# A change to a kernel

A Trainium2 kernel in raw Bass. Each change is traced through the code before it is run; then its result is given, and at the end why.

## The inputs

From the reference program:

~~~python
D_MODEL = 1024
BATCH = 1
SEQ = 2048
DEPTH = 2
GRID_W = 64
CTX_LEN = 256
EPS = 1e-6
GDN_QK_HEADS = 8
GDN_V_HEADS = 16
GDN_HEAD_DIM = 128
GDN_QK_W = GDN_QK_HEADS * GDN_HEAD_DIM
GDN_V_W = GDN_V_HEADS * GDN_HEAD_DIM
GDN_QKV_W = 2 * GDN_QK_W + GDN_V_W
GDN_IN_W = GDN_QKV_W + GDN_V_W + 4 * GDN_V_HEADS
GDN_CHUNK = 64
LRU_W = D_MODEL
LRU_BLOCKS = 4
LRU_BS = LRU_W // LRU_BLOCKS
RG_C = 8.0
CONV_W = 4
CONV_LEFT = 2
N_GDN = (DEPTH + 1) // 2
N_LRU = DEPTH // 2
kernel_name = "hybrid_gdn_rglru_prefix_dit"
~~~

The reference program's inputs, by name, type and shape:

~~~text
x: float32 [1, 2048, 1024]
c: float32 [1, 1024]
ctx: float32 [1, 256, 1024]
c_ctx: float32 [1024]
mod_w: float32 [2, 1024, 3072]
mod_b: float32 [2, 3072]
norm_g: float32 [2, 1024]
gdn_w_in: float32 [1, 1024, 6208]
gdn_conv: float32 [1, 4, 4096]
gdn_a_log: float32 [1, 2, 16]
gdn_dt_bias: float32 [1, 2, 16]
gdn_norm_g: float32 [1, 128]
gdn_w_out: float32 [1, 2048, 1024]
lru_w_in: float32 [1, 1024, 2048]
lru_conv_w: float32 [1, 4, 1024]
lru_conv_b: float32 [1, 1024]
lru_w_r: float32 [1, 2, 4, 256, 256]
lru_b_r: float32 [1, 2, 1024]
lru_w_i: float32 [1, 2, 4, 256, 256]
lru_b_i: float32 [1, 2, 1024]
lru_lambda: float32 [1, 2, 1024]
lru_w_out: float32 [1, 1024, 1024]
final_g: float32 [1024]
~~~

## The kernel

This version passes the check below. Parts that the changes do not touch are left out, as marked.

~~~python
from contextlib import ExitStack
import numpy as np
import concourse.bass as bass
from concourse import mybir
F32 = mybir.dt.float32
F32R = mybir.dt.float32r
F16 = mybir.dt.float16
ACT = mybir.ActivationFunctionType
ALU = mybir.AluOpType
AX = mybir.AxisListType
P = 128
D = 1024
KT = D // P
CTX = 256
SEQ = 2048
GRID_W = 64
ROWS = SEQ // GRID_W
TOK = CTX + SEQ
# ... lines 19 to 22 left out
NV = 16
HD = 128
BLKS = [(0, CTX)] + [(CTX + 512 * i, 512) for i in range(SEQ // 512)]
NB = len(BLKS)
# ... lines 27 to 29 left out
LB = 4
# ... lines 31 to 33 left out
    def sem(name):
        T["sems"].append(nc.alloc_semaphore(name))
        return T["sems"][-1]
# ... lines 37 to 41 left out
def modulation_coefs(dve, T, m, layer, vec, n):
    coef = T["coef"]
    mm = m.rearrange("p (x k) w -> p x w k", x=3)
# ... lines 45 to 51 left out
def phase_modulation(nc, sem, T, io):
    MT = 3 * KT
    NB512 = 3 * D // 512
    T["held"], T["mod_w"], T["sems"] = ExitStack(), io["mod_w"], []
    sem = head_semaphores(nc, T)
# ... lines 57 to 59 left out
    with ExitStack() as ctx:
        sb = lambda n, s, d=F32: ctx.enter_context(nc.sbuf_tensor(n, s, d))
# ... lines 62 to 64 left out
        row = sb("mod_row", [2, 3 * D])
# ... lines 66 to 110 left out
def phase_norm(nc, sem, T, layer, src, hi, lo, col_major):
    n = f"norm{layer}_"
    if layer == 0:
        sem = head_semaphores(nc, T)
    COLS = P // ROWS
    PARTS = COLS if col_major else 1
    HALF = 3 * D // 2
    XB, HB = 3, 3
    ROWS1 = {2 * k + 1: k for k in range(KT)} if layer == 0 else {}
    with ExitStack() as ctx:
        sb = lambda x, s, d=F32: ctx.enter_context(nc.sbuf_tensor(n + x, s, d))
# ... lines 122 to 127 left out
        if ROWS1:
            w1 = [sb(f"w1_{i}", [P, HALF]) for i in range(2)]
            row, MT = w1[0][0:2], HALF // P
# ... lines 131 to 138 left out
        def rows_of(i):
            if not col_major:
                return [(slice(0, P), src[i * P:(i + 1) * P, :])]
            parts = [slice(c * ROWS, (c + 1) * ROWS) for c in range(COLS)]
# ... lines 143 to 151 left out
        with nc.Block() as block:
# ... lines 153 to 216 left out
            def _(pe):
                def turn(i):
# ... lines 219 to 234 left out
def phase_gates(nc, sem, T, io, dram, hi, lo):
    sem = head_semaphores(nc, T)
# ... lines 237 to 239 left out
    MT, HALF = 3 * KT, 3 * D // 2
    ROWS1 = ((0,), (1, 2), (3, 4), (5, 6), (7,))
    with ExitStack() as ctx:
        sb = lambda x, s, d=F32: ctx.enter_context(nc.sbuf_tensor("gate_" + x, s, d))
# ... lines 244 to 266 left out
        row = cgT[0:2, 0:HALF]
# ... lines 268 to 390 left out
                dve.tensor_tensor(g[:], g[:], y[:], ALU.add).then_inc(s["sp"], 1)
# ... lines 392 to 406 left out
                    dve.tensor_copy(cgT[:, c0 * P:c0 * P + m], tp[:, (n % 2) * 512:(n % 2) * 512 + m]).then_inc(s["row"], 1)
# ... lines 408 to 414 left out
PAD_L, PAD_R = 2, 1
RAW = TOK + 2 * (PAD_L + PAD_R)
CONV = RAW - PAD_L - PAD_R
LAT0 = CTX + PAD_L + PAD_R
def known(eng, x):
    return x if isinstance(x, int) else eng.snap(x)
def settle(eng, sem):
    eng.sem_inc(sem, 1)
class Projection:
    def __init__(self, nc, sem, ctx, T, name, w, hi, lo, bases, strides):
        self.ones = T["ones"]
        self.w, self.hi, self.lo, self.bases, self.strides = w, hi, lo, bases, strides
        self.T = len(bases)
        assert self.T % 2 == 0
        sb = lambda x, s, d=F32: ctx.enter_context(nc.sbuf_tensor(name + x, s, d))
# ... lines 430 to 434 left out
        self.s_whi, self.s_split, self.s_mm, self.s_ev = (sem(name + x) for x in ("whi", "split", "mm", "evacuated"))
    def load(self, sp, h, j, first):
# ... lines 437 to 440 left out
        src = self.w.rearrange("(k p) n -> p k n", p=P)[:, :, bass.ds(col, P)]
# ... lines 442 to 453 left out
    def products(self, pe, h, j, blk, first):
        t = h * self.T + j
        b = j % 2
        at, n = BLKS[blk]
# ... lines 458 to 468 left out
def raw_row(raw, blk):
    at, n = BLKS[blk]
    at += PAD_L if blk == 0 else 2 * PAD_L + PAD_R
    return raw[:, at:at + n]
def sequences(row):
    return row[:, 0:CTX], row[:, LAT0:LAT0 + SEQ]
def phase_project_gdn(nc, sem, T, io, dram, hi, lo):
    Q, Z0, K, Z1, V0, V1 = range(6)
    KINDS = ["q", "z", "k", "z", "v", "v"]
# ... lines 478 to 480 left out
    NT = len(KINDS)
    TRB = 4
    with ExitStack() as ctx:
        sb = lambda x, s, d=F32: ctx.enter_context(nc.sbuf_tensor("pj_" + x, s, d))
        pr = Projection(nc, sem, ctx, T, "pj_", io["gdn_w_in"][0], hi, lo, bases, strides)
        raw = sb("raw", [P, RAW])
        acc = sb("acc", [P, CONV])
        act_row = sb("row", [P, TOK])
# ... lines 489 to 506 left out
        with nc.Block() as block:
            @block.sync
            def _(sp):
                sp.dma_start(conv_w[:], io["gdn_conv"]).then_inc(s["const"], 16)
                def store_z(h, j):
# ... lines 512 to 514 left out
                    dst = dram["z"].rearrange("c p n t -> p n c t")[:, bass.ds(head, 1)].rearrange("p o c t -> p (o c) t")
                    for part, src in zip((dst[:, 0:CCH], dst[:, CCH:NCH]), (raw[:, PAD_L:PAD_L + CTX], raw[:, LAT0 + PAD_L:LAT0 + PAD_L + SEQ])):
                        sp.dma_start(part, src.rearrange("p (c t) -> p c t", t=P)).then_inc(s["z_out"], 16)
                def store_fm(h, j):
# ... lines 519 to 521 left out
                    dst = dram["fm"][bass.ds(h0, 1)].rearrange("h c p m t -> p (h c) m t")[:, :, 1 if j == Q else 0]
                    sp.dma_start(dst, act_row[:].rearrange("p (c t) -> p c t", t=P)).then_inc(s["fm_out"], 16)
                def store_tm(h, use, m):
# ... lines 525 to 527 left out
                    dst = dram["tm"][bass.ds(h0, 1)].rearrange("h c p m t -> p (h c) m t")[:, :, m]
# ... lines 529 to 567 left out
            def _(pe):
# ... lines 569 to 578 left out
                def turn(h, j, use):
# ... lines 580 to 688 left out
            def _(dve):
# ... lines 690 to 697 left out
                def conv(h, j, first):
# ... lines 699 to 706 left out
                    tap = lambda m: conv_w[:, m, bass.ds(f, 1)]
                    dve.tensor_scalar(acc[:], raw[:, 0:CONV], tap(0), None, ALU.mult).then_inc(s["conv0"], 1)
# ... lines 709 to 719 left out
def phase_delta_core(nc, sem, T, io, dram):
    T["held"].close()
    NI = NSTEP // 2
# ... lines 723 to 726 left out
    with ExitStack() as ctx:
        sb = lambda x, s, d=F32: ctx.enter_context(nc.sbuf_tensor("dc_" + x, s, d))
        four = lambda x, s, d=F32: [[sb(f"{x}{q}{p}", s, d) for p in range(2)] for q in range(2)]
        two = lambda x, s, d=F32: [sb(f"{x}{p}", s, d) for p in range(2)]
# ... lines 731 to 764 left out
        half = lambda t, c: t[:, c, :]
# ... lines 766 to 771 left out
        def all_cols(t, l, of_r):
            s = 1 << l
            at, step = (s, 2 * P - s) if of_r else (0, 2 * P + s)
# ... lines 775 to 778 left out
        def sweep(body):
            def run(eng):
                at = lambda i: body(i, i % 2, i + 3 < NI, -2 <= i < NI - 2, -1 <= i < NI - 1, i >= 0)
# ... lines 782 to 789 left out
        def wait(eng, sem, value, most=None):
# ... lines 791 to 796 left out
        with nc.Block() as block:
            @block.sync
            def _(sp):
# ... lines 800 to 809 left out
                def load_row(m, n, p):
                    q, row = n % 2, m * 2 + p
# ... lines 812 to 817 left out
                def load_fm(m, n, p):
                    q, row = n % 2, m * 2 + p
# ... lines 820 to 823 left out
                def load_rec(m, n, p):
                    q, row = n % 2, m * 2 + p
# ... lines 826 to 834 left out
                def store(m, n, p):
                    row = m * 2 + p
                    wait(sp, s_ob[p], m * NCH + n + 1)
                    for dr in range(2):
                        dst = dram["o"][dr, chunk(dr, n)].rearrange("p (q h) t -> p q h t", h=2)[:, bass.ds(row, 1)]
                        sp.dma_start(dst.rearrange("p o h t -> p (o h) t"), ob[p][:, dr]).then_inc(s_out[p], 16)
# ... lines 841 to 1134 left out
            def _(dve):
# ... lines 1136 to 1165 left out
                def level(j, l, p):
                    dve.wait_ge(pY[p], j * U + 1 + l)
                    dve.tensor_tensor(all_cols(Y[l - 1][p], l, True), split4(quart(bY[p]), l),
                                      split4(pick[:, l - 1].rearrange("p c t -> p (c t)"), l), ALU.mult).then_inc(eY[p], 1)
# ... lines 1170 to 1172 left out
                def newton(j, p):
                    dve.wait_ge(pX[p], j * U + U)
                    dve.scalar_tensor_tensor(flat(YN[p]), flat(bX[p]), -1.0, id16[:], ALU.mult, ALU.add).then_inc(eX[p], 1)
# ... lines 1176 to 1184 left out
                def faded_v(i, q, p):
                    dve.wait_ge(p_v[p], i + 1)
                    wait(dve, p_up[p], i)
                    dve.tensor_tensor(vs[p][:], bV[:], tok(gr[q][p], Q_ELG), ALU.mult).then_inc(s_vs[p], 1)
                def state(i, q, p):
# ... lines 1190 to 1192 left out
                    dve.tensor_tensor(S[1 - q][p][:], bZ[:], Sd[p][:], ALU.add).then_inc(s_S[p], 1)
# ... lines 1194 to 1223 left out
def pipeline(eng, count, *steps):
    def turn(i, j=None):
# ... lines 1226 to 1245 left out
def raw_under(nc, ctx, name, shape):
    at = -(-nc.sbuf_base // 32) * 32
    ctx.enter_context(nc.sbuf_tensor(name + "_room", shape, F32))
    raw = nc.alloc_sbuf_tensor_at(name + "_raw", shape, F32, offset=at)
    return raw, nc.alloc_sbuf_tensor_at(name, shape, F32R, offset=at)
def load_weights(sp, rows, raw, src, w_load):
    for k in rows:
        sp.dma_start(raw[:, k, :], src[k * P:(k + 1) * P, :]).then_inc(w_load[k], 16)
def weights_high(act, rows, raw, whi, s_hi, w_load):
    for k in rows:
        act.wait_ge(w_load[k], 16)
        act.activation(whi[:, k, :], raw[:, k, :], ACT.Copy).then_inc(s_hi, 1)
def weights_low(eng, rows, own, raw, whi, wlo, s_hi, s_lo):
    for k in rows:
        if k % 2 == own:
            eng.wait_ge(s_hi, k + 1)
            eng.tensor_tensor(wlo[:, k, :], raw[:, k, :], whi[:, k, :].bitcast(F32), ALU.subtract).then_inc(s_lo[own], 1)
# ... lines 1263 to 1265 left out
        for half, bank in enumerate(banks):
# ... lines 1267 to 1270 left out
def phase_output_gdn(nc, sem, T, io, dram):
    with ExitStack() as ctx:
        sb = lambda x, s, d=F32: ctx.enter_context(nc.sbuf_tensor("og_" + x, s, d))
        two = lambda x, s, d=F32: [sb(f"{x}{j}", s, d) for j in range(2)]
        whi = sb("whi", [P, NV, D], F32R)
        raw, wlo = raw_under(nc, ctx, "og_wlo", [P, NV, D])
        EARLY, LATE = range(4), range(4, NV)
        gate = sb("gate", [P, 2, D])
        of, ob = sb("of", [P, NV, P]), sb("ob", [P, NV, P])
        z = sb("z", [P, NV, P])
        hi, lo = two("hi", [P, NV, P], F32R), two("lo", [P, NV, P], F32R)
# ... lines 1282 to 1291 left out
        w_lo, load_o, load_x, stored = ([sem(f"og_{x}{j}") for j in range(2)]
                                                for x in ("w_lo", "load_o", "load_x", "stored"))
        with nc.Block() as block:
            @block.sync
            def _(sp):
                def loads_o(i, j, w, first):
# ... lines 1298 to 1303 left out
                    for d, buf in enumerate((of, ob)):
                        sp.dma_start(buf[:], dram["o"][d, bass.ds(c, 1)].rearrange("o p n t -> (o p) n t")).then_inc(load_o[j], 16)
                def load_zp(i, j, w, first):
                    c = known(sp, i * 1 + 0)
                    if not is_first(i):
                        sp.wait_ge(s["lo"], i)
                        settle(sp, s["turn"])
                    sp.dma_start(z[:], dram["z"][bass.ds(c, 1)].rearrange("o p n t -> (o p) n t")).then_inc(s["load_z"], 16)
                def store(i, j, w, first):
                    c = known(sp, i * 1 + 0)
                    sp.wait_ge(s["final"], i + 1)
                    settle(sp, s["turn"])
                    sp.dma_start(dram["tokens1"][bass.ds(c * P, P), :], xt[j][:]).then_inc(stored[j], 16)
                def load_res(i, j, w, first):
                    c = known(sp, i * 1 + 0)
                    if not first:
                        sp.wait_ge(stored[j], (i - j) * 8)
                        settle(sp, s["turn"])
                    sp.dma_start(xt[j][:], io["tokens"][bass.ds(c * P, P), :]).then_inc(load_x[j], 16)
# ... lines 1323 to 1327 left out
                for j in range(2):
                    sp.wait_ge(stored[j], 8 * NCH)
# ... lines 1330 to 1340 left out
            def _(act):
# ... lines 1342 to 1347 left out
                def high(i, j, w, first):
# ... lines 1349 to 1351 left out
                    act.activation(hi[j][:], z[:], ACT.Copy).then_inc(s["hi"], 1)
                def norms(i, j, w, first):
                    act.wait_ge(s["add"], i + 1)
# ... lines 1355 to 1359 left out
            def _(pe):
                for w in range(2):
                    gate_rows(pe, T["coef"], 0, w, T["ident"], yp[w], s["gate"])
                pe.wait_ge(s["gate_read"], 2)
                def turn(i, j, w, first):
# ... lines 1365 to 1370 left out
                def products(i, j, w, first):
                    pe.wait_ge(s["lo"], i + 1)
                    if not first:
                        pe.wait_ge(s["gated"], i - 1)
                    if is_first(i):
                        row_products(pe, NV, yp[j], hi[j], lo[j], whi, wlo, w_lo).then_inc(s["y"], 1)
                        return
                    for half in range(2):
                        m = 0
                        for l, r in ((hi, whi), (hi, wlo), (lo, whi)):
                            for k in range(NV):
                                t = pe.matmul(yp[j][half][:], l[j][:, k, :], r[:, k, half * 512:(half + 1) * 512],
# ... lines 1383 to 1385 left out
                pipeline(pe, NCH, (0, turn), (-1, products))
            @block.vector
            def _(dve):
                for w in range(2):
                    dve.wait_ge(s["gate"], w + 1)
                    for half in range(2):
                        t = dve.tensor_copy(gate[:, w, half * 512:(half + 1) * 512], yp[w][half][:])
                    t.then_inc(s["gate_read"], 1)
                def early(i, j, w, first):
                    if is_first(i):
                        weights_low(dve, EARLY, 1, raw, whi, wlo, s["w_hi"], w_lo)
                def late(i, j, w, first):
                    if is_first(i):
                        weights_low(dve, LATE, 1, raw, whi, wlo, s["w_hi"], w_lo)
                def turned(i, j, w, first):
# ... lines 1401 to 1404 left out
                    for b in range(4):
                        v = z[:, 4 * b:4 * b + 4].rearrange("p a t -> p (a t)")
                        t = dve.scalar_tensor_tensor(v, tp[b][:], zg[:], v, ALU.mult, ALU.mult)
                    t.then_inc(s["oT"], 1)
                def add(i, j, w, first):
                    dve.wait_ge(load_o[j], (i - j) * 16 + 32)
                    dve.tensor_tensor(of[:], of[:], ob[:], ALU.add).then_inc(s["add"], 1)
                def low(i, j, w, first):
                    dve.wait_ge(s["hi"], i + 1)
                    if not first:
                        dve.wait_ge(s["y"], i - 1)
                    dve.tensor_tensor(lo[j][:], z[:], hi[j][:].bitcast(F32), ALU.subtract).then_inc(s["lo"], 1)
# ... lines 1417 to 1423 left out
                def residual(i, j, w, first):
                    dve.wait_ge(s["y"], i + 1)
                    if not is_first(i):
                        dve.wait_ge(s["final"], i)
                    for half in range(2):
                        h = slice(half * 512, (half + 1) * 512)
                        t = dve.tensor_tensor(y[:, h], yp[j][half][:], gate[:, w, h], ALU.mult)
                    t.then_inc(s["gated"], 1)
                    dve.wait_ge(s["gated"], i + 1)
                    dve.wait_ge(load_x[j], (i - j) * 8 + 16)
                    dve.tensor_tensor(xt[j][:], xt[j][:], y[:], ALU.add).then_inc(s["final"], 1)
                pipeline(dve, NCH, (0, turned), (1, add), (0, low), (0, late), (1, norms), (1, early), (-1, residual))
def phase_project_lru(nc, sem, T, io, dram, hi, lo):
    with ExitStack() as ctx:
# ... lines 1438 to 1449 stand in the diff
            with eng.Fori(1, KT) as h:
                for j in range(NT):
                    stage(h, j, False)
        with nc.Block() as block:
            @block.sync
            def _(sp):
                sp.dma_start(cw[:], io["lru_conv_w"]).then_inc(s["const"], 16)
# ... lines 1457 to 1471 stand in the diff
                    for j in range(NT):
# ... lines 1473 to 1480 stand in the diff
            @block.tensor
            def _(pe):
                def stage(h, j, first):
                    for blk in range(NB):
                        pr.products(pe, h, j, blk, first and j == 0)
                sweep(pe, stage)
            @block.scalar
            def _(act):
                act.wait_ge(s["pads"], 2)
                def stage(h, j, first):
# ... lines 1491 to 1499 stand in the diff
                for j in range(NT):
# ... lines 1501 to 1519 stand in the diff
    NU = 2 * S2 * LB
    WIDE = [(g, CTX + 1024 * n) for g in range(2) for n in range(2)]
    FILL = [WIDE[0:1], WIDE[1:2], [(0, 0), (1, 0)], WIDE[2:3], WIDE[3:4]]
    PER = len(FILL)
    RING = 4
    XR = 3
    with ExitStack() as ctx:
        sb = lambda x, s, d=F32: ctx.enter_context(nc.sbuf_tensor("sc_" + x, s, d))
        two = lambda x, s, d=F32: [sb(f"{x}{j}", s, d) for j in range(2)]
# ... lines 1529 to 1535 stand in the diff
        br, bi = sb("br", [P, 2, KT]), sb("bi", [P, 2, KT])
# ... lines 1537 to 1559 stand in the diff
                def w_loads(b):
                    if b >= 2:
                        sp.wait_ge(s["ev"], 4 * (b - 1) * PER)
                    for d in range(2):
                        for g, w in enumerate(("lru_w_r", "lru_w_i")):
                            sp.dma_start(w_raw[b % 2][:, d, g], io[w][d][b].rearrange("(k p) n -> p k n", p=P)).then_inc(load_w[b % 2], 16)
# ... lines 1566 to 1573 stand in the diff
                    sp.dma_start(gate[:], dram["gate1"][k][:, CTX:TOK]).then_inc(s["gate_load"], 16)
# ... lines 1575 to 1590 stand in the diff
                    if b + 1 < LB:
                        x_load(2 * b + 3)
                    mixed_store(2 * b)
                    gate_load(2 * b + 1)
                mixed_store(KT - 1)
                sp.wait_ge(s["stored"], 16 * KT)
            @block.tensor
            def _(pe):
# ... lines 1599 to 1605 stand in the diff
                            pe.wait_ge(s["ev"], i - RING + 1)
                        for c, g, at, w in pieces(parts):
                            m = 0
                            for l, r in ((whi, xhi), (whi, xlo), (wlo, xhi)):
                                for k in range(2):
                                    q = pe.matmul(bank[i % RING][:, c:c + w], l[b % 2][:, d, g, k, t * P:(t + 1) * P],
                                                  r[b % 2][:, k, at:at + w], start=(m == 0), stop=(m == 5))
                                    m += 1
                        q.then_inc(s["mm"], 1)
            @block.scalar
            def _(act):
# ... lines 1617 to 1628 stand in the diff
                act.activation(tl[:], tl[:], ACT.Exp, scale=-1.0).then_inc(s["le"], 1)
                act.wait_ge(s["le"], 1)
                act.activation(tl[:], tl[:], ACT.Ln, bias=1.0).then_inc(s["ln"], 1)
                act.wait_ge(s["rates"], 1)
                for u, b, t, d in units:
                    at_row = slice(2 * b + t, 2 * b + t + 1)
                    for n, parts in enumerate(FILL):
                        if n == 0 and u >= 2:
                            act.wait_ge(s["scan"], u - 1)
                        if n == 2 and u >= 3:
                            act.wait_ge(s["mix"], (u - 3) // 2 + 1) if u % 2 else act.wait_ge(s["sum"], (u - 4) // 2 + 1)
                        act.wait_ge(s["mm"], u * PER + n + 1)
                        w = CTX if len(parts) == 2 else 1024
                        for c, (g, at) in enumerate(parts):
                            q = act.activation((I[u % 3] if g else A[d])[:, at:at + w], bank[(u * PER + n) % RING][:, c * w:(c + 1) * w],
                                               ACT.Sigmoid, bias=(bi if g else br)[:, d, at_row])
                        q.then_inc(s["ev"], 1)
                    act.wait_ge(s["ev"], (u + 1) * PER)
                    act.activation(Tn[d][:], A[d][:], ACT.Tanh, scale=c4[:, d, at_row]).then_inc(s["tanh"], 1)
# ... lines 1648 to 1670 stand in the diff
                dve.tensor_tensor(lam[:], lam[:], tl[:], ALU.add).then_inc(s["lq"], 1)
                dve.wait_ge(s["lq"], 1)
                dve.tensor_scalar(c4[:], lam[:], 0.5 * RG_C, None, ALU.mult)
                dve.tensor_scalar(nc8[:], lam[:], -RG_C, None, ALU.mult).then_inc(s["rates"], 1)
                def mix(k):
                    even, odd = I[2 * k % 3], I[(2 * k + 1) % 3]
                    dve.tensor_tensor(even[:, CTX:TOK], even[:, CTX:TOK], odd[:, CTX:TOK], ALU.add).then_inc(s["sum"], 1)
                    dve.wait_ge(s["sum"], k + 1)
                    dve.wait_ge(s["gate_load"], 16 * (k + 1))
                    dve.tensor_tensor(gate[:], even[:, CTX:TOK], gate[:], ALU.mult).then_inc(s["mix"], 1)
# ... lines 1681 to 1695 stand in the diff
                    dve.wait_ge(s["b"], u + 1)
                    turn = lambda v: v if d == 0 else v[:, ::-1]
                    edge = CTX - 1 if d == 0 else 0
                    for sl, start, done in ((slice(0, CTX), 0.0, "ctx_scan"), (slice(CTX, TOK), H[:, edge:edge + 1], "scan")):
                        dve.tensor_tensor_scan(turn(H[:, sl]), turn(A[d][:, sl]), turn(H[:, sl]), start,
                                               ALU.mult, ALU.add).then_inc(s[done], 1)
                        dve.wait_ge(s[done], u + 1)
                    if d:
                        mix(u // 2)
def phase_output_lru(nc, sem, T, io, dram, out):
    NTL = SEQ // P
    COLS = P // ROWS
    with ExitStack() as ctx:
        sb = lambda x, s, d=F32: ctx.enter_context(nc.sbuf_tensor("ol_" + x, s, d))
        two = lambda x, s, d=F32: [sb(f"{x}{j}", s, d) for j in range(2)]
        raw = sb("w32", [P, KT, D])
        whi, wlo = sb("whi", [P, KT, D], F32R), sb("wlo", [P, KT, D], F32R)
        gate, fg = sb("gate", [P, D]), sb("final_g", [P, D])
        mx, xt, y = two("mix", [P, KT, P]), two("x", [P, D]), two("y", [P, D])
        hi, lo = two("hi", [P, KT, P], F32R), two("lo", [P, KT, P], F32R)
        ss, rs = two("ss", [P, 1]), two("rs", [P, 1])
        yp = [[ctx.enter_context(nc.psum_tensor(f"ol_y{j}{i}", [P, 512], F32)) for i in range(2)] for j in range(2)]
        gp = [ctx.enter_context(nc.psum_tensor(f"ol_g{i}", [P, 512], F32)) for i in range(2)]
        names = ("const", "w_hi", "gate", "gate_read", "hi", "lo", "y", "gated", "res", "sum", "root", "recip", "final", "turn")
        s = {q: sem("ol_" + q) for q in names}
        w_load = [sem(f"ol_w_load{k}") for k in range(KT)]
        w_lo, load_m, load_x, stored = ([sem(f"ol_{x}{j}") for j in range(2)] for x in ("w_lo", "load_m", "load_x", "stored"))
        with nc.Block() as block:
            @block.sync
            def _(sp):
                def weights(i, j, w, first):
                    if is_first(i):
                        load_weights(sp, range(KT), raw, io["lru_w_out"], w_load)
                        sp.dma_start(fg[:], io["final_g"].partition_broadcast(P)).then_inc(s["const"], 16)
                def load_mix(i, j, w, first):
                    at = known(sp, i * P)
                    if not first:
                        sp.wait_ge(s["lo"], i - 1)
                        settle(sp, s["turn"])
                    sp.dma_start(mx[j][:], dram["mixed"].rearrange("k p t -> p k t")[:, :, bass.ds(at, P)]).then_inc(load_m[j], 16)
                columns = lambda t: t.rearrange("(r c) d -> c r d", c=GRID_W)
                def load_res(i, j, w, first):
                    at = known(sp, i * COLS)
                    if not first:
                        sp.wait_ge(s["final"], i - 1)
                        settle(sp, s["turn"])
                    src = columns(dram["tokens1"][CTX:TOK, :])[bass.ds(at, COLS)]
                    for c in range(COLS):
                        sp.dma_start(xt[j][c * ROWS:(c + 1) * ROWS, :], src[c]).then_inc(load_x[j], 16)
                def store(i, j, w, first):
                    at = known(sp, i * COLS)
                    sp.wait_ge(s["final"], i + 1)
                    settle(sp, s["turn"])
                    dst = columns(out)[bass.ds(at, COLS)]
                    for c in range(COLS):
                        sp.dma_start(dst[c], y[j][c * ROWS:(c + 1) * ROWS, :]).then_inc(stored[j], 16)
                pipeline(sp, NTL, (2, load_mix), (2, weights), (-1, store), (1, load_res))
                for j in range(2):
                    sp.wait_ge(stored[j], 8 * NTL * COLS)
            @block.gpsimd
            def _(pool):
                def weights(i, j, w, first):
                    if is_first(i):
                        weights_low(pool, range(KT), 0, raw, whi, wlo, s["w_hi"], w_lo)
                def low(i, j, w, first):
                    pool.wait_ge(s["hi"], i + 1)
                    if not first:
                        pool.wait_ge(s["y"], i - 1)
                    pool.tensor_tensor(lo[j][:], mx[j][:], hi[j][:].bitcast(F32), ALU.subtract).then_inc(s["lo"], 1)
                pipeline(pool, NTL, (1, low), (1, weights))
            @block.scalar
            def _(act):
                def weights(i, j, w, first):
                    if is_first(i):
                        weights_high(act, range(KT), raw, whi, s["w_hi"], w_load)
                def high(i, j, w, first):
# ... lines 1772 to 1774 left out
                    act.activation(hi[j][:], mx[j][:], ACT.Copy).then_inc(s["hi"], 1)
# ... lines 1776 to 1782 left out
            def _(pe):
                gate_rows(pe, T["coef"], 1, 0, T["ident"], gp, s["gate"])
                def products(i, j, w, first):
                    pe.wait_ge(s["lo"], i + 1)
                    if is_first(i):
                        pe.wait_ge(s["gate_read"], 1)
                        row_products(pe, KT, yp[j], hi[j], lo[j], whi, wlo, w_lo).then_inc(s["y"], 1)
# ... lines 1790 to 1802 left out
            def _(dve):
                dve.wait_ge(s["gate"], 1)
# ... lines 1805 to 1809 left out
                dve.wait_ge(s["const"], 16)
                def residual(i, j, w, first):
                    dve.wait_ge(s["y"], i + 1)
                    if not first:
                        dve.wait_ge(stored[j], (i - j) * 8 * COLS)
                    for half in range(2):
                        h = slice(half * 512, (half + 1) * 512)
                        t = dve.tensor_tensor(y[j][:, h], yp[j][half][:], gate[:, h], ALU.mult)
                    t.then_inc(s["gated"], 1)
                    dve.wait_ge(s["gated"], i + 1)
                    dve.wait_ge(load_x[j], (i - j) * 8 * COLS + 16 * COLS)
                    dve.tensor_tensor(xt[j][:], xt[j][:], y[j][:], ALU.add).then_inc(s["res"], 1)
                def final(i, j, w, first):
# ... lines 1823 to 1825 left out
                    dve.scalar_tensor_tensor(y[j][:], xt[j][:], rs[j][:], fg[:], ALU.mult, ALU.mult).then_inc(s["final"], 1)
                pipeline(dve, NTL, (0, residual), (-1, final))
def build(nc, io, dram, out):
    with ExitStack() as ctx:
        taken = []
        def sem(name):
            taken.append(nc.alloc_semaphore(name))
            return taken[-1]
# ... lines 1834 to 1837 left out
        T = {
            "ident": ctx.enter_context(nc.sbuf_tensor("ident", [P, P], F32)),
            "ones": ctx.enter_context(nc.sbuf_tensor("ones", [P, P], F32)),
            "coef": ctx.enter_context(nc.sbuf_tensor("coef", [P, 2, 3, 2, KT], F32)),
            "eps": ctx.enter_context(nc.sbuf_tensor("eps_col", [P, 1], F32)),
        }
        phase_modulation(nc, sem, T, io)
        with ExitStack() as c2:
            hi = c2.enter_context(nc.sbuf_tensor("h0_hi", [P, KT, TOK], F32R))
            lo = c2.enter_context(nc.sbuf_tensor("h0_lo", [P, KT, TOK], F32R))
            phase_norm(nc, sem, T, 0, io["tokens"], hi, lo, False)
            phase_gates(nc, sem, T, io, dram, hi, lo)
            phase_project_gdn(nc, sem, T, io, dram, hi, lo)
        phase_delta_core(nc, sem, T, io, dram)
        reuse_semaphores()
        phase_output_gdn(nc, sem, T, io, dram)
        with ExitStack() as c2:
            hi = c2.enter_context(nc.sbuf_tensor("h1_hi", [P, KT, TOK], F32R))
            lo = c2.enter_context(nc.sbuf_tensor("h1_lo", [P, KT, TOK], F32R))
            phase_norm(nc, sem, T, 1, dram["tokens1"], hi, lo, True)
            phase_project_lru(nc, sem, T, io, dram, hi, lo)
        phase_scan(nc, sem, T, io, dram)
        phase_output_lru(nc, sem, T, io, dram, out)
def kernel(**inputs):
# ... lines 1862 to 1881 left out
        "lru_w_in": a["lru_w_in"], "lru_conv_w": cols(a["lru_conv_w"][0]), "lru_conv_b": cols(a["lru_conv_b"][0]),
        "lru_w_r": a["lru_w_r"][0], "lru_b_r": cols(a["lru_b_r"][0]), "lru_w_i": a["lru_w_i"][0],
        "lru_b_i": cols(a["lru_b_i"][0]), "lru_lambda": cols(a["lru_lambda"][0]), "lru_w_out": a["lru_w_out"][0],
        "ident": np.eye(P, dtype=np.float32), "ident16": np.tile(np.eye(P, dtype=np.float16), (1, 4)),
        "tri": np.stack([i <= j, i >= j], 1).astype(np.float32),
        "incl": np.stack([i <= j, i >= j], 1).astype(np.float32),
        "strict": np.stack([i > j, i < j], 1).astype(np.float32),
        "levels": lev,
    }
    io = {k: nc.dram_tensor("in_" + k, v.shape, mybir.dt.from_np(v.dtype), kind="ExternalInput").ap()
          for k, v in arrays.items()}
    scratch = {
# ... lines 1894 to 1900 stand in the diff
    build(nc, io, dram, out)
    r = run_bass_kernel_spmd(nc, [{"in_" + k: v for k, v in arrays.items()}], core_ids=[0])
    return r.results[0]["out"].reshape(1, SEQ, D)
~~~

## The check

Each version is built for the chip and then run in the instruction-level simulator with its race detector on. The run must end, and the outputs must be finite and agree with the reference within bounds. A version can fail by a data race, a semaphore race, a deadlock, NaN or inf, wrong values, a read of memory that it has not written, or a refusal by the build. The simulator fills memory that was never written with NaN and refuses most reads of bytes that still belong to an earlier tile.

## Change 1, to the kernel above

~~~diff
--- before.py
+++ after.py
@@ -1438,12 +1438,14 @@
         sb = lambda x, s, d=F32: ctx.enter_context(nc.sbuf_tensor("pl_" + x, s, d))
         NT = 2
         pr = Projection(nc, sem, ctx, T, "pl_", io["lru_w_in"][0], hi, lo, [0, D], [P, P])
-        raw = [sb(f"raw{j}", [P, RAW]) for j in range(2)]
-        acc = [sb(f"acc{j}", [P, CONV]) for j in range(2)]
+        raw0, xlo = raw_under(nc, ctx, "pl_xlo", [P, RAW])
+        raw = [raw0, sb("raw1", [P, RAW])]
+        acc, xhi = sb("acc", [P, CONV]), sb("xhi", [P, CONV], F32R)
         cw, cb = sb("conv_w", [P, 4, KT]), sb("conv_b", [P, KT])
-        names = ("const", "pads", "conv0", "conv1", "conv2", "ready0", "ready1", "turn")
+        names = ("const", "pads", "conv0", "conv1", "conv2", "ready", "x_hi", "x_lo", "turn", "stored_xc", "stored_hi", "stored_lo",
+                 "stored_gate")
         s = {q: sem("pl_" + q) for q in names}
-        stored = [sem(f"pl_stored{j}") for j in range(2)]
+        in_raw = lambda row: (row[:, PAD_L:PAD_L + CTX], row[:, LAT0 + PAD_L:LAT0 + PAD_L + SEQ])
         def sweep(eng, stage):
             for j in range(NT):
                 stage(0, j, True)
@@ -1457,15 +1459,26 @@
                 sp.dma_start(cb[:], io["lru_conv_b"]).then_inc(s["const"], 16)
                 for j in range(NT):
                     pr.load(sp, 0, j, True)
+                def store(row, name, parts):
+                    dst = dram[name][bass.ds(row, 1)].rearrange("o p t -> (o p) t")
+                    for d, src in zip((dst[:, 0:CTX], dst[:, CTX:TOK]), parts):
+                        sp.dma_start(d, src).then_inc(s["stored_" + {"gate1": "gate", "xhi": "hi", "xlo": "lo"}.get(name, name)], 16)
                 def stage(h, j, more):
                     if more:
                         pr.load(sp, h + 1, j, False)
                     row = known(sp, h * 1 + 0)
-                    sp.wait_ge(s[f"ready{j}"], h + 1)
-                    settle(sp, s["turn"])
-                    dst = dram["xc" if j == 0 else "gate1"][bass.ds(row, 1)].rearrange("o p t -> (o p) t")
-                    for d, src in zip((dst[:, 0:CTX], dst[:, CTX:TOK]), sequences(acc[j])):
-                        sp.dma_start(d, src).then_inc(stored[j], 16)
+                    if j == 0:
+                        sp.wait_ge(s["ready"], h + 1)
+                        settle(sp, s["turn"])
+                        store(row, "xc", sequences(acc))
+                    else:
+                        sp.wait_ge(s["x_hi"], h + 1)
+                        settle(sp, s["turn"])
+                        store(row, "xhi", [x.bitcast(F32) for x in sequences(xhi)])
+                        sp.wait_ge(s["x_lo"], h + 1)
+                        store(row, "xlo", [x.bitcast(F32) for x in in_raw(xlo)])
+                        sp.wait_ge(pr.s_ev, h * (NT * NB) + NT * NB)
+                        store(row, "gate1", in_raw(raw[1]))
                 for j in range(NT):
                     stage(0, j, True)
                 with sp.Fori(1, KT - 1) as h:
@@ -1473,8 +1486,8 @@
                         stage(h, j, True)
                 for j in range(NT):
                     stage(KT - 1, j, False)
-                for j in range(NT):
-                    sp.wait_ge(stored[j], 32 * KT)
+                for q in ("xc", "hi", "lo", "gate"):
+                    sp.wait_ge(s["stored_" + q], 32 * KT)
             @block.gpsimd
             def _(pool):
                 sweep(pool, lambda h, j, first: pr.split(pool, h, j, first))
@@ -1491,9 +1504,14 @@
                     for blk in range(NB):
                         act.wait_ge(pr.s_mm, (h * NT + j) * NB + blk + 1)
                         if blk == 0 and not first:
-                            act.wait_ge(s[f"ready{j}"], h)
+                            act.wait_ge(s["stored_gate" if j else "stored_lo"], h * 32)
                         act.activation(raw_row(raw[j], blk), pr.bank[blk][:, 0:BLKS[blk][1]],
                                        ACT.Silu if j else ACT.Copy).then_inc(pr.s_ev, 1)
+                        if j and blk == 2:
+                            act.wait_ge(s["ready"], h + 1)
+                            if not first:
+                                act.wait_ge(s["stored_hi"], h * 32)
+                            act.activation(xhi[:], acc[:], ACT.Copy).then_inc(s["x_hi"], 1)
                 sweep(act, stage)
             @block.vector
             def _(dve):
@@ -1501,19 +1519,22 @@
                     dve.memset(raw[j][:], 0.0).then_inc(s["pads"], 1)
                 dve.wait_ge(s["const"], 32)
                 def stage(h, j, first):
+                    if j:
+                        dve.wait_ge(s["x_hi"], h + 1)
+                        for o, x, y in zip(in_raw(xlo), sequences(acc), sequences(xhi)):
+                            t = dve.tensor_tensor(o, x, y.bitcast(F32), ALU.subtract)
+                        t.then_inc(s["x_lo"], 1)
+                        return
                     dve.wait_ge(pr.s_ev, (h * NT + j) * NB + NB)
                     if not first:
-                        dve.wait_ge(stored[j], h * 32)
-                    if j:
-                        dve.tensor_copy(acc[j][:], raw[j][:, PAD_L:PAD_L + CONV]).then_inc(s["ready1"], 1)
-                        return
+                        dve.wait_ge(s["stored_xc"], h * 32)
                     tap = lambda m: cw[:, m, bass.ds(h, 1)]
-                    dve.tensor_scalar(acc[j][:], raw[j][:, 0:CONV], tap(0), cb[:, bass.ds(h, 1)], ALU.mult, ALU.add
+                    dve.tensor_scalar(acc[:], raw[0][:, 0:CONV], tap(0), cb[:, bass.ds(h, 1)], ALU.mult, ALU.add
                                       ).then_inc(s["conv0"], 1)
                     for m in (1, 2, 3):
                         dve.wait_ge(s[f"conv{m - 1}"], h + 1)
-                        dve.scalar_tensor_tensor(acc[j][:], raw[j][:, m:m + CONV], tap(m), acc[j][:], ALU.mult, ALU.add
-                                                 ).then_inc(s[f"conv{m}"] if m < 3 else s["ready0"], 1)
+                        dve.scalar_tensor_tensor(acc[:], raw[0][:, m:m + CONV], tap(m), acc[:], ALU.mult, ALU.add
+                                                 ).then_inc(s[f"conv{m}"] if m < 3 else s["ready"], 1)
                 sweep(dve, stage)
 def phase_scan(nc, sem, T, io, dram):
     S2 = 2
@@ -1529,7 +1550,8 @@
         w_raw, wlo = zip(*(raw_under(nc, ctx, f"sc_wlo{j}", [P, 2, 2, 2, 256]) for j in range(2)))
         whi = two("whi", [P, 2, 2, 2, 256], F32R)
         xc = [sb(f"xc{j}", [P, TOK]) for j in range(XR)]
-        xhi, xlo = two("xhi", [P, S2, TOK], F32R), two("xlo", [P, S2, TOK], F32R)
+        xhi_in, xhi = zip(*(raw_under(nc, ctx, f"sc_xhi{j}", [P, S2, TOK]) for j in range(2)))
+        xlo_in, xlo = zip(*(raw_under(nc, ctx, f"sc_xlo{j}", [P, S2, TOK]) for j in range(2)))
         gate = sb("gate", [P, SEQ])
         A, Tn = two("A", [P, TOK]), two("T", [P, TOK])
         I = [sb(f"I{j}", [P, TOK]) for j in range(3)]
@@ -1537,23 +1559,18 @@
         lam, c4, nc8 = sb("lam", [P, 2, KT]), sb("c4", [P, 2, KT]), sb("nc8", [P, 2, KT])
         tl = sb("tl", [P, 2, KT])
         bank = [ctx.enter_context(nc.psum_tensor(f"sc_b{i}", [P, 1024], F32)) for i in range(RING)]
-        names = ("const", "la", "le", "ln", "lp", "lq", "rates", "w_hi", "w_lo", "x_hi", "x_lo", "mm", "ev", "tanh",
+        names = ("const", "la", "le", "ln", "lp", "lq", "rates", "w_hi", "w_lo", "mm", "ev", "tanh",
                  "a", "root", "ix", "grown", "b", "ctx_scan", "scan", "sum", "mix", "gate_load", "stored")
         s = {q: sem("sc_" + q) for q in names}
         load_w = [sem(f"sc_load_w{j}") for j in range(2)]
         load_x = [sem(f"sc_load_x{j}") for j in range(XR)]
+        load_h = [sem(f"sc_load_h{j}") for j in range(2)]
         units = [(u, u // 4, u // 2 % 2, u % 2) for u in range(NU)]
         def pieces(parts):
             if len(parts) == 2:
                 return [(c * CTX, g, at, CTX) for c, (g, at) in enumerate(parts)]
             return [(c, g, at + c, 512) for g, at in parts for c in (0, 512)]
-        def split_after(u):
-            b = u // 4
-            if b + 1 < LB and u % 4 == 0:
-                return 2 * b + 2
-            if b + 1 < LB and u % 4 == 2:
-                return 2 * b + 3
-            return None
+        w_split_after = lambda u: u // 4 + 1 if u % 4 == 0 and u // 4 + 1 < LB else None
         with nc.Block() as block:
             @block.sync
             def _(sp):
@@ -1566,8 +1583,12 @@
                 def x_load(r):
                     if r >= XR:
                         sp.wait_ge(s["ix"], 2 * (r - XR) + 2)
-                        sp.wait_ge(s["x_lo"], r - XR + 1)
                     sp.dma_start(xc[r % XR][:], dram["xc"][r]).then_inc(load_x[r % XR], 16)
+                def halves_load(b):
+                    if b >= 2:
+                        sp.wait_ge(s["ev"], 4 * (b - 1) * PER)
+                    for half, name in ((xhi_in, "xhi"), (xlo_in, "xlo")):
+                        sp.dma_start(half[b % 2][:], dram[name][2 * b:2 * b + 2].rearrange("s p t -> p s t")).then_inc(load_h[b % 2], 16)
                 def gate_load(k):
                     if k:
                         sp.wait_ge(s["stored"], 16 * k)
@@ -1575,16 +1596,18 @@
                 def mixed_store(k):
                     sp.wait_ge(s["mix"], k + 1)
                     sp.dma_start(dram["mixed"][k], gate[:]).then_inc(s["stored"], 16)
-                x_load(0)
                 w_loads(0)
-                x_load(1)
+                halves_load(0)
                 for dst, src in ((br, "lru_b_r"), (bi, "lru_b_i"), (lam, "lru_lambda")):
                     sp.dma_start(dst[:], io[src]).then_inc(s["const"], 16)
+                x_load(0)
                 gate_load(0)
+                x_load(1)
                 for b in range(LB):
                     if b + 1 < LB:
+                        w_loads(b + 1)
+                        halves_load(b + 1)
                         x_load(2 * b + 2)
-                        w_loads(b + 1)
                     if b:
                         mixed_store(2 * b - 1)
                         gate_load(2 * b)
@@ -1599,7 +1622,7 @@
                 for u, b, t, d in units:
                     if u % 4 == 0:
                         pe.wait_ge(s["w_lo"], b + 1)
-                        pe.wait_ge(s["x_lo"], 2 * b + 2)
+                        pe.wait_ge(load_h[b % 2], 32 * (b // 2 + 1))
                     for n, parts in enumerate(FILL):
                         i = u * PER + n
                         if i >= RING:
@@ -1617,12 +1640,7 @@
                 def w_split(b):
                     act.wait_ge(load_w[b % 2], 64 * (b // 2 + 1))
                     act.activation(whi[b % 2][:], w_raw[b % 2][:], ACT.Copy).then_inc(s["w_hi"], 1)
-                def x_split(r):
-                    act.wait_ge(load_x[r % XR], 16 * (r // XR + 1))
-                    act.activation(xhi[r // 2 % 2][:, r % 2], xc[r % XR][:], ACT.Copy).then_inc(s["x_hi"], 1)
-                x_split(0)
                 w_split(0)
-                x_split(1)
                 act.wait_ge(s["const"], 48)
                 act.activation(tl[:], lam[:], ACT.Abs).then_inc(s["la"], 1)
                 act.wait_ge(s["la"], 1)
@@ -1648,23 +1666,14 @@
                     act.wait_ge(s["tanh"], u + 1)
                     act.activation(A[d][:], A[d][:], ACT.Exp, scale=nc8[:, d, at_row]).then_inc(s["a"], 1)
                     act.activation(Tn[d][:], Tn[d][:], ACT.Sqrt).then_inc(s["root"], 1)
-                    r = split_after(u)
-                    if r is not None:
-                        x_split(r)
-                        if r % 2 == 0:
-                            w_split(r // 2)
+                    if w_split_after(u):
+                        w_split(w_split_after(u))
             @block.vector
             def _(dve):
                 def w_split(b):
                     dve.wait_ge(s["w_hi"], b + 1)
                     dve.tensor_tensor(wlo[b % 2][:], w_raw[b % 2][:], whi[b % 2][:].bitcast(F32), ALU.subtract).then_inc(s["w_lo"], 1)
-                def x_split(r):
-                    dve.wait_ge(s["x_hi"], r + 1)
-                    dve.tensor_tensor(xlo[r // 2 % 2][:, r % 2], xc[r % XR][:], xhi[r // 2 % 2][:, r % 2].bitcast(F32),
-                                      ALU.subtract).then_inc(s["x_lo"], 1)
-                x_split(0)
                 w_split(0)
-                x_split(1)
                 dve.wait_ge(s["ln"], 1)
                 dve.tensor_scalar(lam[:], lam[:], -1.0, 0.0, ALU.mult, ALU.max).then_inc(s["lp"], 1)
                 dve.wait_ge(s["lp"], 1)
@@ -1681,15 +1690,14 @@
                 for u, b, t, d in units:
                     H, row = I[u % 3], 2 * b + t
                     dve.wait_ge(s["ev"], (u + 1) * PER)
+                    if d == 0:
+                        dve.wait_ge(load_x[row % XR], 16 * (row // XR + 1))
                     dve.tensor_tensor(H[:], H[:], xc[row % XR][:], ALU.mult).then_inc(s["ix"], 1)
                     dve.wait_ge(s["ix"], u + 1)
                     dve.wait_ge(s["a"], u + 1)
                     dve.scalar_tensor_tensor(H[:], A[d][:], 1.0, H[:], ALU.add, ALU.mult).then_inc(s["grown"], 1)
-                    r = split_after(u)
-                    if r is not None:
-                        x_split(r)
-                        if r % 2 == 0:
-                            w_split(r // 2)
+                    if w_split_after(u):
+                        w_split(w_split_after(u))
                     dve.wait_ge(s["grown"], u + 1)
                     dve.wait_ge(s["root"], u + 1)
                     dve.tensor_tensor(H[:], Tn[d][:], H[:], ALU.mult).then_inc(s["b"], 1)
@@ -1894,7 +1902,7 @@
         "gates": (NCH, P, NQ * 2 * NQTY * 2), "cgrow": (2 * NV, TOK),
         "fm": (NQ, NCH, P, 2, P), "tm": (NQ, NCH, P, 3, P), "z": (NCH, P, NV, P),
         "o": (2, NCH, P, NV, P), "tokens1": (TOK, D),
-        "xc": (KT, P, TOK), "gate1": (KT, P, TOK), "mixed": (KT, P, SEQ),
+        "xc": (KT, P, TOK), "xhi": (KT, P, TOK), "xlo": (KT, P, TOK), "gate1": (KT, P, TOK), "mixed": (KT, P, SEQ),
     }
     dram = {k: nc.dram_tensor("scratch_" + k, v, F32, kind="Internal").ap() for k, v in scratch.items()}
     out = nc.dram_tensor("out", (SEQ, D), F32, kind="ExternalOutput").ap()
~~~

### Trace

1. The diff, hunk by hunk.
 - `phase_project_lru` buffers: `raw[0]` becomes an F32 view over the same bytes as `xlo` (F32R); `raw1` stays; `acc` becomes single; `xhi` is a new F32R [P, CONV].
 - Semaphores: `ready`, `x_hi`, `x_lo` and four `stored_*`.
 - Sync stage: stores `xc` at j=0; `xhi`, `xlo` and `gate1` at j=1. The final waits become four of 32*KT.
 - Scalar stage: new store waits, and an `xhi` Copy after block 2 of j=1.
 - Vector stage: j=1 subtracts into `xlo`; j=0 convolves into `acc`.
 - `phase_scan`: `xhi`/`xlo` are loaded by DMA through F32 views, with `load_h` added; `x_split`, `x_hi` and `x_lo` go; sync order changes; Vector waits on `load_x`.
 - Scratch gains `xhi` and `xlo`.

2. Layout. TOK = 2304, RAW = 2310, CONV = 2307, LAT0 = 259. `raw_row` puts block 0 at column 2 and block 1 (at=256) at 261. `in_raw` takes 2:258 and 261:2309, the same columns. `sequences(acc)` takes 0:256 and 259:2307, ending exactly at CONV. The subtraction pairs widths 256 and 2048. Do the pads survive the alias? `xlo` is written only in the `in_raw` columns, and Scalar writes the same ones, so columns 0:2, 258:261 and 2309 keep the memset zeros. Closed.

3. Space. The project phase goes from two `raw` and two `acc` to raw0, raw1, acc, xhi, of equal widths. In scan, four halves of 18432 bytes stay four halves. `raw_under` puts both views over a reserved room, with `at` rounded to 32. The room of 9240 bytes is not a multiple of 32. Would the view slip past it? That needs the allocator to start a room below `at`. The long-lived `eps_col` is only 4 bytes wide and `og_wlo` is placed after it in the passing code, which suggests rounded starts. No growth follows.

4. Project, h=0. Scalar waits `pads` 2 and evacuates five blocks of j=0: s_ev=5. Vector waits `(0*2+0)*5+5` = 5 and convolves, each step waiting on the previous; the last gives `ready`=1. Sync waits `ready` 1 and stores `xc` (+32). Scalar on j=1 does blocks 0, 1, 2, waits `ready` 1, copies all of `acc` to `xhi`: `x_hi`=1. Vector waits that, which also implies the conv reads of raw0 are complete, and writes `xlo`. Only the second subtraction increments `x_lo`; the Trainium skill on PSUM gives VectorE's queue as strict FIFO. That is queue order; both subtractions are ordinary Vector operations, and its VectorE page says a next op does not start until the pipe empties after the earlier one, so the last completion covers the first. Closed.

5. Project, h=1. Can Scalar overwrite raw0 while `xlo` is stored? `act.wait_ge(s["stored_gate" if j else "stored_lo"], h * 32)` asks for 32, both stores of h=0. Those followed `x_lo` 1, so Vector's write is done too. Vector's conv waits s_ev 15, thus after that chain, and `stored_xc` 32 frees `acc` from the DMA. Scalar's read of `acc` ended with `x_hi` 1, which Vector waited on. Scalar's second `xhi` write waits `stored_hi` 32 and `ready` 2; Vector's read of the old `xhi` came before `x_lo` 1, already behind `stored_lo`. Every reader is covered.

6. Raw1 and the gate. Sync waits `h * (NT * NB) + NT * NB`: 10 at h=0, 80 at h=7, the tenth block of each turn. The next writer waits `stored_gate` h*32. The two DMAs sharing each semaphore are waited only at their full sum, and the next pair cannot issue before the reader of the earlier sum has passed: the DMA page's warning about two transfers filling one count is met. The totals are 32*8 = 256, matching the last waits.

7. Can the project phase lock? Scalar (h,0) needs Sync's (h-1,1) stores of `xlo`. Sync there needs `x_hi` h, `x_lo` h and s_ev h*10, all from turn h-1, plus `pr.load(h,1)`, whose waits are left out. The store waits themselves need nothing from (h,0). `ready` h+1 at Scalar's (h,1) block 2 needs the conv of (h,0), whose five evacuations are before it in Scalar's order. No cycle in the printed lines.

8. `settle` stands after the `x_hi` wait but not after the `x_lo` and s_ev waits, though those DMAs also take a register row. Is it required? `turn` is never waited on in the printed lines, and the wait itself precedes the DMA on Sync's own stream, so data order does not rest on it. Whether the builder needs it is not printed; this stays a residual risk.

9. Scan, who writes `xhi`? `halves_load(b)` writes through `xhi_in`/`xlo_in`, F32 to F32, hence no cast; the DMA page ties casts to GpSimd, and the F32 view avoids one. The bytes were rounded by Scalar and Vector as F32R before storing, so a bitwise copy keeps them. PE waits `load_h[b % 2]` 32*(b//2+1): 32, 32, 64, 64. Refill b=2 waits `ev` 20, all of units 0 to 3 evacuated, so PE's reads are complete; b=3 waits 40. Nothing writes under the F32R name itself; the Trainium skill does not say that a matmul needs its producer typed so.

10. `xc` and `load_x`. Row r is read by units 2r and 2r+1. Vector waits at d==0: row 0 needs 16, row 3 (slot 0) needs 32, row 7 (slot 1) needs 48. Refill r waits `ix` 2(r-3)+2: r=3 needs 2, r=7 needs 10. The removed `x_lo` wait guarded a read that no longer exists. Closed.

11. Sync order against deadlock. b=0: w_loads(1), halves_load(1), x_load(2) free; x_load(3) needs ix 2; mixed_store(0), gate_load(1). b=1: w_loads(2) needs ev 20; unit 3 needs mix 1 and scan 2, with gate 0 present. Then x_load(4) needs ix 4, mixed_store(1), gate_load(2), x_load(5) needs ix 6, mixed_store(2), gate_load(3). Unit 5 needs mix 2, using gate 1, present. b=2: w_loads(3) needs ev 40; unit 7 needs mix 3, using gate 2, present. At u=4 Scalar waits load_w[0] 128, issued after ev 20; at u=8 load_w[1] 128, after ev 40. x_load(6) needs ix 8 and x_load(7) ix 10; unit 9 needs mix 4, using gate 3, present. Row 6 is needed first at unit 12. No cycle.

12. Weight split. `w_split_after` gives 1, 2, 3 at u=0, 4, 8 and None elsewhere; none is zero, so the truth test is sound. `whi[0]` is rewritten at u=4 after load_w 128, hence after ev 20. `w_hi`/`w_lo` counts match `b + 1`. Closed.

13. DRAM and semaphores. `xhi`/`xlo` scratch is (KT, P, TOK); rows 2b and 2b+1 are the S2=2 slots. The project block ends only after all stores land. Semaphores grow by three in project and by none in scan; the exact pool is left out, but the rise is small.

14. Weighing. No race, cycle or wrong index was found. The riskiest new access is Scalar's rewrite of raw0 over `xlo`, closed by the `stored_lo` wait at `h * 32`. What remains is builder behaviour: F32R operands filled through an F32 view, and unsettled waits before register-addressed DMAs. The forecast is a pass.

Verdict before the run: it passes the check (chance of passing: 77 in 100).

### Result

The version read memory that it had not written, or went out of bounds.

~~~text
RuntimeError: Attempt to read data for sbuf tensor sc_xhi0_14224 (id: 230) accessed memory that's potentially conflicting with
  - sc_xhi0_raw_14223 (line 1249, 
~~~

## Trying a fix

The message, cut after "line 1249, ", refuses a read of sc_xhi0 because its bytes conflict with sc_xhi0_raw. Numbers 14224 and id 230 are the reader's; 14223 and line 1249, in `raw_under`, are the raw view's. `halves_load` writes only `xhi_in`; the sole reader, PE's `matmul`, names `xhi`. Nothing ever writes `xhi`, so the semaphore wait orders the bytes but leaves them the raw view's. `xlo_in`/`xlo` has the same slip. Elsewhere `raw_under` is sound: `w_split` reads `w_raw` and writes `wlo` before PE reads `wlo`, refills included. The repair must write each half under its F32R name after its load. A `bitcast(F32)` destination would leave the operand without an F32R writer; an in-place Pool copy follows the proven `wlo` pattern, and Pool is unused in this phase.

~~~diff
--- before.py
+++ after.py
@@ -1560,5 +1560,5 @@
         tl = sb("tl", [P, 2, KT])
         bank = [ctx.enter_context(nc.psum_tensor(f"sc_b{i}", [P, 1024], F32)) for i in range(RING)]
-        names = ("const", "la", "le", "ln", "lp", "lq", "rates", "w_hi", "w_lo", "mm", "ev", "tanh",
+        names = ("const", "la", "le", "ln", "lp", "lq", "rates", "w_hi", "w_lo", "x_in", "mm", "ev", "tanh",
                  "a", "root", "ix", "grown", "b", "ctx_scan", "scan", "sum", "mix", "gate_load", "stored")
         s = {q: sem("sc_" + q) for q in names}
@@ -1618,4 +1618,10 @@
                 mixed_store(KT - 1)
                 sp.wait_ge(s["stored"], 16 * KT)
+            @block.gpsimd
+            def _(pool):
+                for b in range(LB):
+                    pool.wait_ge(load_h[b % 2], 32 * (b // 2 + 1))
+                    for full, half in ((xhi, xhi_in), (xlo, xlo_in)):
+                        pool.tensor_copy(full[b % 2][:], half[b % 2][:]).then_inc(s["x_in"], 1)
             @block.tensor
             def _(pe):
@@ -1623,5 +1629,5 @@
                     if u % 4 == 0:
                         pe.wait_ge(s["w_lo"], b + 1)
-                        pe.wait_ge(load_h[b % 2], 32 * (b // 2 + 1))
+                        pe.wait_ge(s["x_in"], 2 * (b + 1))
                     for n, parts in enumerate(FILL):
                         i = u * PER + n
~~~

Both halves are now written as `xhi` and `xlo` before PE reads them, and values already rounded survive the copy. PE waits for 2, 4, 6 and 8. Refills wait on `ev`, which follows PE's wait on `x_in`, so Pool has finished by then. SBUF use is unchanged. The risks are one more semaphore from a pool whose size is not printed, Pool's handling of the F32R copy over the same bytes, and a later fault hidden so far. Chance of passing: 82 in 100.

The patched version passed the check.

The run confirms that the two-name read was the refused access. It was not run on a chip. The copies rewrite the same bytes, so the patch only quiets the check. "The repair must write each half under its F32R name" is too strong: loading and reading under one name would also remove the mismatch. No printed run tested the claim about a `bitcast(F32)` destination.

## Why change 1 failed

The rule comes from the check: most reads are refused when their bytes still belong to another tensor, and a semaphore wait orders accesses without changing which tensor owns the bytes. Before the change, Scalar and Vector wrote `xhi` and `xlo` under their own names. In the projection, Vector still writes `xlo` itself before its store. On a chip the refused form would likely work (not run): both views share `offset=at`, and 32 is the full sum of the two loads.

The trace in hindsight. Step 9 went wrong. It wrote "Nothing writes under the F32R name itself", which is the fault, and then treated a question of who owns the bytes as one of dtype. The printed `raw_under` shows two tensors at one offset, and `halves_load` beside the matmul shows a write by one and a read by the other. The check's text on bytes of an earlier tile should have been applied there. Step 14 carried this forward as builder behaviour and ranked the `stored_lo` rewrite as riskier.

Step 4 leaned on the pipeline drain to show that the last subtraction's increment covers the first. The Trainium skill's VectorE page says the drain is not a data-visibility fence, so that ground does not support the closure. Its conclusion is not shown false: the queue is strict FIFO, the stale reads on that page are those of an op right behind the writer, and the readers here wait for the second subtraction's completion. The two waits that step 8 found without a `settle` stay so in the patched version, which passed.

To carry over. When two tensors share bytes, as those made by `raw_under` do, list for each of the two names the writes and reads: a write through one name followed by a read of the same bytes through the other, with no write of those bytes through that other name in between, is in most cases refused here, even when a semaphore orders them. Where only the dtype must differ, consider one allocation with a `bitcast` at the read, and check that the build takes it.
